# A change to a kernel

A Trainium2 kernel in Tile. Each change is traced through the code before it is run; then its result is given, and at the end why.

## The inputs

From the reference program:

~~~python
D_MODEL = 2048
BATCH = 1
SEQ = 512
DEPTH = 1
PLE_DIM = 256
A_HEADS = 16
A_KV_GROUPS = 4
A_REP = A_HEADS // A_KV_GROUPS
HEAD_DIM = 64
A_WIDTH = A_HEADS * HEAD_DIM
A_KV_WIDTH = A_KV_GROUPS * HEAD_DIM
CMP_LEN = 32
CMP_STRIDE = 16
CMP_RATIO = CMP_LEN // CMP_STRIDE
SEL_BLOCK = 64
SEL_TOP_N = 16
WINDOW = 512
Q_BLOCK = 128
FORCE_BONUS = 1000.0
B_WIDTH = D_MODEL // 2
B_GROUPS = 8
B_GROUP_DIM = B_WIDTH // B_GROUPS
B_CHUNK = 128
N_BRANCHES = 2
NEG = -1e30
EPS = 1e-6
IN_SPLITS = [A_WIDTH,
             6 * A_KV_WIDTH,
             3 * A_HEADS,
             A_WIDTH,
             2 * B_WIDTH,
             B_WIDTH,
             N_BRANCHES * D_MODEL]
IN_WIDTH = int(sum(IN_SPLITS))
SPLIT_IDX = [int(c) for c in np.cumsum(IN_SPLITS)[:-1]]
kernel_name = "hybrid_nsa_gmlp_gated_block"
_drawn_inputs = setup_inputs
def setup_inputs(seed: int = 0) -> dict:
    key = jax.random.key(seed)
    ks = jax.random.split(key, 24)
    f32 = jnp.float32
    nrm = lambda k, shape, sc: jax.random.normal(k, shape, f32) * sc
    L = DEPTH
    return {
        "x": nrm(ks[0], (BATCH, SEQ, D_MODEL), 1.0),
        "p": nrm(ks[1], (DEPTH, BATCH, SEQ, PLE_DIM), 1.0),
        "norm_g": 1.0 + nrm(ks[2], (L, D_MODEL), 0.05),
        "w_in": nrm(ks[3], (L, D_MODEL, IN_WIDTH), D_MODEL ** -0.5),
        "cmp_pe_k": nrm(ks[4], (L, CMP_LEN, HEAD_DIM), 0.1),
        "cmp_w1_k": nrm(ks[5], (L, CMP_LEN, HEAD_DIM, HEAD_DIM), (CMP_LEN * HEAD_DIM) ** -0.5),
        "cmp_w2_k": nrm(ks[6], (L, HEAD_DIM, HEAD_DIM), HEAD_DIM ** -0.5),
        "cmp_pe_v": nrm(ks[7], (L, CMP_LEN, HEAD_DIM), 0.1),
        "cmp_w1_v": nrm(ks[8], (L, CMP_LEN, HEAD_DIM, HEAD_DIM), (CMP_LEN * HEAD_DIM) ** -0.5),
        "cmp_w2_v": nrm(ks[9], (L, HEAD_DIM, HEAD_DIM), HEAD_DIM ** -0.5),
        "ln_v_g": 1.0 + nrm(ks[10], (L, B_WIDTH), 0.05),
        "ln_v_b": nrm(ks[11], (L, B_WIDTH), 0.02),
        "sgu_w": nrm(ks[12], (L, B_GROUPS, B_CHUNK, B_CHUNK), B_CHUNK ** -0.5),
        "sgu_b": 1.0 + nrm(ks[13], (L, B_GROUPS, B_CHUNK), 0.05),
        "w_up_a": nrm(ks[14], (L, A_WIDTH, D_MODEL), A_WIDTH ** -0.5),
        "w_up_b": nrm(ks[15], (L, B_WIDTH, D_MODEL), B_WIDTH ** -0.5),
        "w_out": nrm(ks[16], (L, D_MODEL, D_MODEL), D_MODEL ** -0.5),
        "w_ple": nrm(ks[17], (L, PLE_DIM, D_MODEL), PLE_DIM ** -0.5),
        "w_ple_gate": nrm(ks[18], (L, D_MODEL, D_MODEL), D_MODEL ** -0.5),
        "final_g": 1.0 + nrm(ks[19], (D_MODEL,), 0.05),
    }
def setup_inputs(seed=0):
    import zlib
    import numpy as np
    out = dict(_drawn_inputs(seed))
    spreads = {}
    factors = {'norm_g': 2.693,
     'cmp_pe_k': 8.0,
     'cmp_w1_k': 4.451,
     'cmp_w2_k': 4.421,
     'cmp_pe_v': 21.044,
     'ln_v_g': 8.0,
     'ln_v_b': 33.621,
     'sgu_b': 6.026}
    for name, (base, spread) in spreads.items():
        noise = np.random.default_rng([zlib.crc32(name.encode()), seed]).standard_normal(out[name].shape)
        drawn = base * np.exp(spread * noise) if base else spread * noise
        out[name] = __import__('jax').numpy.asarray(drawn.astype(out[name].dtype))
    for name, factor in factors.items():
        out[name] = (out[name] * factor).astype(out[name].dtype)
    return out
~~~

## The kernel

This version passes the check below. Parts that the changes do not touch are left out, as marked.

~~~python
import math
from collections import deque
from contextlib import ExitStack
from functools import partial
import numpy as np
import concourse.bass as bass
import concourse.tile as tile
from concourse import mybir
from concourse._compat import with_exitstack
from concourse.masks import make_identity
F32 = mybir.dt.float32
F32R = mybir.dt.float32r
# ... lines 13 to 16 left out
PSUM = bass.MemoryType.PSUM
P = 128
S = 512
D = 2048
TT = S // P
KT = D // P
HEADS = 16
GROUPS = 4
HD = 64
# ... lines 26 to 32 left out
    def __init__(self, name, kind, w, c0, cols, kt, act, evac, banks=None, tail=0, c2=None,
                 pairs=("15", "63", "7", "24"), after=None, made=None, order=None):
        self.name, self.kind, self.w, self.c0, self.cols, self.kt = name, kind, w, c0, cols, kt
        self.pairs, self.after, self.made, self.order = pairs, after, made, order
# ... lines 37 to 53 left out
def kernel_body(ctx: ExitStack, tc: tile.TileContext, x, p, norm_g, w_in,
# ... lines 55 to 65 left out
    acts = ctx.enter_context(tc.tile_pool(name="acts", bufs=1))
    psum = ctx.enter_context(tc.tile_pool(name="psum", bufs=2, space=PSUM))
    def bank(kind, name):
        return psum.tile([P, 512], F32, tag=kind, name=name)
# ... lines 70 to 81 left out
    ob_h = acts.tile([P, 8, S], F32R, name="ob_h")
    ob_l = acts.tile([P, 8, S], F32R, name="ob_l")
# ... lines 84 to 122 left out
    def split(hi, lo, src, scale=None, later=False):
        high(hi, src, scale)
        if later:
            deferred.append(lambda: low(hi, lo, src, scale))
        else:
            low(hi, lo, src, scale)
# ... lines 129 to 133 left out
    last_sub, before = [], []
# ... lines 135 to 145 left out
    def add_job(job):
        jobs.append(job)
        if job.kind == "S":
# ... lines 149 to 161 left out
            rows = {"b11": (0, job.c0), "b12": (0, c2), "b22": (half, c2), "b21": (half, job.c0)}
# ... lines 163 to 236 left out
    def split_to(i, more=1):
# ... lines 238 to 273 left out
    def gemm():
        si = 0
        for job in jobs:
            if job.kind == "S":
# ... lines 278 to 280 left out
                for p, j in products(job):
# ... lines 282 to 284 left out
                    hi, lo, _ = parts.pop(si)
                    si += 1
                    b = BANK_OF[p]
                    if b not in sets:
                        sets[b] = [bank(job.banks[b], f"ps_{job.name}{b}{t}") for t in range(2)]
                    for i in range(2):
                        k = 2 * j + i
                        st, sp = k == 0 and p in "152", k == half - 1
                        for t in range(2):
# ... lines 294 to 296 left out
                            nc.tensor.matmul(o, ah, hi[:, i], start=st, stop=False, skip_group_check=go)
                            nc.tensor.matmul(o, ah, lo[:, i], start=False, stop=False, skip_group_check=go)
                            nc.tensor.matmul(o, al, hi[:, i], start=False, stop=sp, skip_group_check=go)
# ... lines 300 to 310 left out
            if job.kind == "T":
                ps = bank("g", "ps_" + job.name)
            else:
                ps = [bank(b, f"ps_{job.name}{t}") for t, b in enumerate(job.banks)]
            k = 0
            while k < job.kt - job.tail:
# ... lines 317 to 320 left out
                hi, lo, _ = parts.pop(si)
                for j in range(n):
# ... lines 323 to 330 left out
                    else:
# ... lines 332 to 334 left out
                        for t in range(TT):
                            o, sl = ps[t][:, :job.cols], slice(t * P, t * P + P)
# ... lines 337 to 346 left out
            if job.tail:
# ... lines 348 to 350 left out
                for t in range(TT):
                    sl = slice(t * P, t * P + P)
                    for i, (hi, lo, _) in enumerate(wt):
# ... lines 354 to 367 left out
    def fill(n):
        for _ in range(n):
# ... lines 370 to 376 left out
    def o_row(ft, sl=slice(None)):
# ... lines 378 to 380 left out
    def kk(b, g):
        return g * 2 + b
    halves = slice(0, 64), slice(64, 128)
    def store_keys(st, b, a):
        for i, o in enumerate(st):
            for rows in halves:
                for src, g in zip(halves, (kk(b, 2 * a), kk(b, 2 * a + 1))):
                    nc.gpsimd.dma_start(key_dram[i][rows, g], o[src])
    def evac_kw(a):
        def f(ps):
            st = [stream.tile([P, S], F32R, tag=tag, name="kw" + tag, bufs=n) for tag, n in (("hi", 4), ("lo", 3))]
            split(*st, ps)
# ... lines 393 to 395 left out
    def mtile(tag, shape, dtype, name):
        return mix["pool"].tile(shape, dtype, tag=tag, name=name, bufs=2 if tag == "v" else 1)
    def evac_vw(ps):
        w = {}
        def part(t):
            def f():
                o = (quad["pool"].tile([P, GROUPS, 2 * HD], F32R, tag="hs", name="vw", bufs=3) if t > 1 else
                     mtile("v", [P, GROUPS, 2 * HD], F32R, "vw"))
                if t == 2:
                    w["g"] = mtile("g1", [P, TT, 48], F32, "gates")
                split(o[:, :, 0:HD], o[:, :, HD:], ps[t][:, :256].rearrange("p (g d) -> p g d", g=GROUPS), later=True)
                nc.scalar.activation(w["g"][:, t], ps[t][:, 256:304], AF.Tanh, scale=0.5)
                deferred.append(lambda: nc.gpsimd.dma_start(v_dram[:, 1, t], o))
            return f
        def last():
            g = w["g"]
            nc.vector.tensor_scalar(out=g, in0=g, scalar1=1.0, scalar2=0.5, op0=ALU.add, op1=ALU.mult)
            nc.gpsimd.dma_start(kvg_dram[:, 512:704], g.rearrange("p t c -> p (t c)"))
        background.extend([part(t) for t in (2, 3, 0, 1)] + [last])
    qs, pre = {}, {}
    def new_q(h):
        return pre["qs"][:, h % 6]
    def evac_q(ft):
        def f(ps):
            for hh in range(2):
                h = 2 * ft + hh
                sc = 0.125 / SLOPE[h]
                if ft == 0:
                    q = quad["pool"].tile([P, S], F32R, tag="hs", name="q", bufs=3) if hh else mtile("g0", [P, S], F32R, "q")
# ... lines 425 to 428 left out
                a = slice(64 * hh, 64 * hh + 64)
                b = slice(64 - 64 * hh, 128 - 64 * hh)
                def first(q=q, a=a, sc=sc):
                    high(q[a], ps[a], sc)
                def rest(q=q, a=a, b=b, sc=sc, h=h):
# ... lines 434 to 436 left out
                    else:
                        qs[h] = q
                if ft < 2:
                    first()
                    (later if hh else deferred.append)(rest)
                elif hh:
                    later(lambda first=first, rest=rest: (first(), deferred.append(rest)))
# ... lines 444 to 449 left out
    def evac_za(ft):
        def f(ps):
            parts = [slice(a, a + 256) for a in (256, 0) if (ft, a) in half_done]
# ... lines 453 to 458 left out
            def gate():
# ... lines 460 to 463 left out
                if len(parts) == 1:
                    a = 256 - parts[0].start
                    nc.gpsimd.tensor_copy(o_row(ft, slice(a, a + 256)), t[:, a:a + 256])
# ... lines 467 to 470 left out
    zs = "t", "t", "g", "g"
    pl_in, ple_t = {}, {}
    dram = ctx.enter_context(tc.tile_pool(name="dram", bufs=1, space=bass.MemoryType.DRAM))
    spill = dram.tile([S, D], F32, name="spill")
    ob_dram = dram.tile([P, 2, 8, S], F32R, name="ob_d")
    s3_dram = dram.tile([P, 2, 8, 256], F32R, name="s3_d")
    x12_dram = dram.tile([P, 2, 8, 256], F32R, name="x12_d")
    kv_dram = dram.tile([S, 1024], F32, name="kv_d")
    key_dram = [dram.tile([P, 8, S], F32R, name=f"key{i}_d") for i in range(2)]
    v_dram = dram.tile([P, 2, TT, GROUPS, 2 * HD], F32R, name="v_d")
    kvg_dram = dram.tile([P, 704], F32, name="kvg_d")
    def places_of(t):
        return (t[:, 0:256].rearrange("p (i g n) -> p i g n", i=2, g=GROUPS), t[:, 256:512].rearrange("p (g d) -> p g d", g=GROUPS),
                t[:, 512:704].rearrange("p (t c) -> p t c", t=TT))
    q_dram = dram.tile([P, 4, S], F32R, name="q_d")
    w1_dram = dram.tile([P, 8, 2, 2, 2, HD], F32R, name="w1_d")
    tok_dram = dram.tile([P, 8, 2, 260], F32R, name="tok_d")
    sob_dram = {pq: dram.tile([P, 2, 2, 4, 256], F32R, name=f"sob{pq}_d") for pq in ("56", "37")}
    ln_dram = dram.tile([P, 2, 1024], F32, name="ln_d")
    y_dram = dram.tile([S, D], F32, name="y_d")
    ws_dram = dram.tile([P, 8, P], F32, name="ws_d")
    def evac_ple(cg):
        def f(ps):
            o = pl_in["out"][:, cg]
            for t in ((0, 1, 2, 3), (2, 3, 0, 1))[cg % 4 == 2]:
                if "dddd dddd aaaa adad".split()[cg][t] == "a":
                    nc.scalar.copy(o[:, t], ps[t])
# ... lines 498 to 517 left out
    u_dram, vn_dram, zb_dram = (dram.tile([S, 1024], F32, name=n) for n in ("u_d", "vn_d", "zb_d"))
    def block(t, c):
        return slice(t * P, t * P + P), slice(c, c + 512)
    def later(f):
        deferred.append(lambda: deferred.append(f))
    def part_act(p, k, t):
        sl = slice(t * P, t * P + P)
        if p in "124":
            k, sl = k + 8 * (p != "1"), slice(t * P + 256 * (p == "4"), t * P + 256 * (p == "4") + P)
            return act_h(k, sl), act_l(k, sl)
        if p == "7":
            sl = slice(t * P + 256, t * P + 256 + P)
            return act_h(k, sl), act_l(k, sl)
        return sum_part(p, k, sl), sum_part(p, k, slice(t * P + 256, t * P + 256 + P))
    def evac_quad(final, place=None, tiles=True, minus=False, c21=None, swap=False):
        keep = {}
        def e(p, ps):
            if p in "156":
                tag, pool, bufs = {"15"[swap]: ("s1", quad["pool"], 2), "51"[swap]: ("hi", stream, 4), "6": ("lo", stream, 3)}[p]
                keep[p] = [pool.tile([P, 512], F32, tag=tag, name="keep" + p, bufs=bufs) for _ in range(2)]
                for t in range(2):
                    nc.scalar.copy(keep[p][t], ps[t])
            elif p in "372":
                other, row, c = {"3": ("6", 0, 512), "7": ("5", 2, 512), "2": ("1", 0, 0)}[p]
                for t in range(2):
# ... lines 543 to 548 left out
                    later(lambda o=o, t=t: final(row + t, c, o, o))
# ... lines 550 to 558 left out
    def final_vn(t, c, o, src):
# ... lines 560 to 563 left out
        later(rest)
# ... lines 565 to 575 left out
    def final_kv(t, c, o, src):
        if src is not o:
            nc.scalar.copy(o, src)
# ... lines 579 to 586 left out
    def ob_act(p, k, t):
# ... lines 588 to 590 left out
        return (o[:, k + (4 if p in "24" else 0), a:a + P] for o in (ob_h, ob_l))
# ... lines 592 to 594 left out
    gate_dram = [dram.tile([S, D], F32, name=f"gate{n}") for n in range(2)]
    def final_gate(n, c0):
        def f(t, c, o, src):
            nc.scalar.activation(o, src, AF.Tanh, scale=0.5)
            deferred.append(lambda: nc.scalar.dma_start(gate_dram[n][block(t, c0 + c)], o))
        return f
    def after_last(p, j):
        if j == 3 and p == "7":
            for q in range(2):
                for i, a in enumerate((act_h, act_l)):
                    nc.gpsimd.dma_start(a(slice(4 * q, 4 * q + 4), hi_t), x12_dram[:, i, 4 * q:4 * q + 4])
        elif j == 3 and p in "56":
            nc.gpsimd.dma_start(*((ob_h, key_dram[0]) if p == "5" else (ob_l, key_dram[1])))
# ... lines 608 to 613 left out
    def last_c21(t):
        return pre["c21"][:, t]
    for q, (c, n) in enumerate(((0, 0), (0, 1), (1024, 0), (1024, 1))):
        block_job(f"m{q}", w_in, C_M + D * n + c, evac_quad(final_gate(n, c), c21=last_c21 if q == 3 else None),
                  after=after_last if q == 3 else None)
    for s in "z0 q2 q3 z1 q4 q5 z2 q6 q7 z3 z4 z5 z6 z7".split():
# ... lines 620 to 627 left out
    def load_gate(n, cg, t, rows=(0, 4)):
        gate_tiles[n, cg] = t
        a, b = rows
# ... lines 631 to 721 left out
    def evac_last(ps, t):
# ... lines 723 to 743 left out
        def put(cg):
            c = slice(512 * cg, 512 * cg + 512)
            rows, o = out[t * P:t * P + P, c], x2_tiles[cg][:, t]
# ... lines 747 to 833 left out
    with tc.tile_pool(name="xin", bufs=4, side="right") as xin:
# ... lines 835 to 938 left out
    def sgu_items():
# ... lines 940 to 956 left out
        def mask(hf):
            def f():
                b = bank("g", "ps_w")
                for j in range(4):
                    nc.tensor.transpose(b[:, j * P:j * P + P], w["wn"][hf][:, j], ident)
                def store():
                    o = mtile(f"g{hf}", [P, 4, P], F32, "ws")
                    nc.vector.tensor_tensor(out=o, in0=b.rearrange("p (g t) -> p g t", g=4),
                                            in1=w["tri"].unsqueeze(1).to_broadcast([P, 4, P]), op=ALU.mult)
                    nc.gpsimd.dma_start(ws_dram[:, 4 * hf:4 * hf + 4], o)
# ... lines 967 to 969 left out
    def w1_items():
        t = {}
        def load(n, c):
            def f():
                t[n, c] = mtile("v", [P, 8, HD], F32, "w1r")
# ... lines 975 to 977 left out
        def parts(n, c):
            def f():
                st = [mtile(f"g{i}", [P, 8, HD], F32R, "w1p") for i in range(2)]
                def store():
                    for i, o in enumerate(st):
# ... lines 983 to 990 left out
    def conv_items():
        t = {}
        def load(i):
            def f():
                c = 512 + P * i if i < 4 else P * (i - 4)
                t[i] = mtile("v", [P, TT, P], F32, "kv")
# ... lines 997 to 999 left out
                for h in range(2):
                    for r in range(2):
                        nc.gpsimd.dma_start(t[i][:, 2 * h + r].rearrange("p (e d) -> p e d", e=2), kv_dram[
                            256 * h:256 * h + 256, c + HD * r:c + HD * r + HD].rearrange("(p e) d -> p e d", e=2))
            return f
        def turn(i):
            def f():
                b = bank("g", "ps_kv")
                for j in range(TT):
                    nc.tensor.transpose(b[:, j * P:j * P + P], t[i][:, j if i >= 4 else 2 * (j % 2) + j // 2], ident)
                st = [mtile(f"g{j}", [P, S], F32R, "kvp") for j in range(2)]
# ... lines 1011 to 1021 left out
        def values_load(a):
            def f():
                t["v", a] = mtile("v", [P, 2, 256], F32, "vs")
                nc.gpsimd.dma_start(t["v", a], kv_dram[256 * a:256 * a + 256, 256:512].rearrange("(t p) c -> p t c", p=P))
            return f
        def values_parts(i):
            def f():
                o = mtile(f"g{i % 2}", [P, GROUPS, 2 * HD], F32R, "vsp")
                split(o[:, :, 0:HD], o[:, :, HD:], t["v", i // 2][:, i % 2].rearrange("p (g d) -> p g d", g=GROUPS), later=True)
                deferred.append(lambda: nc.gpsimd.dma_start(v_dram[:, 0, i], o))
            return f
        def pe_load():
            t["pe"] = mtile("v", [NCMP, 2, 2, HD], F32, "pe")
            for n, pe in enumerate((pe_k, pe_v)):
                for i in range(2):
                    nc.gpsimd.dma_start(t["pe"][:, n, i], pe)
        def pe_turn():
            b = bank("g", "ps_pe")
            for n in range(2):
                nc.tensor.transpose(b[:, NCMP * n:NCMP * n + NCMP], t["pe"][:, n].rearrange("l i d -> l (i d)"), ident[:NCMP, :NCMP])
            st = [mtile(f"g{j}", [P, 8, 4], F32R, "pep") for j in range(2)]
            def rest():
                for n in range(2):
                    src = b[:, NCMP * n:NCMP * n + NCMP].rearrange("p (s o e) -> p e o s", s=2, o=8)
                    for e, rows in enumerate(halves):
                        h, l = (o[rows, :, 2 * n:2 * n + 2] for o in st)
                        nc.vector.tensor_copy(h, src[rows, e])
                        nc.vector.tensor_tensor(out=l, in0=src[rows, e], in1=h.bitcast(F32), op=ALU.subtract)
                for j, o in enumerate(st):
# ... lines 1051 to 1056 left out
    def chain_items():
        t = {}
        def load(o):
            t[o] = [mtile("v", [P, 260], F32R, "tok") for _ in range(2)] + [mtile(f"g{o % 2}", [P, 2, 2, P], F32R, "w1")]
# ... lines 1061 to 1063 left out
        def step(o):
            def f():
                if o == 0:
                    t["hid"] = [bank("g", f"ps_hid{i}")[:, :260] for i in range(2)]
# ... lines 1068 to 1076 left out
        def first():
            t["h0"] = mtile("g0", [P, 260], F32, "h0")
            nc.scalar.copy(t["h0"], t["hid"][0])
            t["w2"] = mtile("g1", [P, 2, HD], F32, "w2")
            for n, w2 in enumerate((w2_k, w2_v)):
                for i in range(2):
                    nc.gpsimd.dma_start(t["w2"][64 * n:64 * n + 64, i], w2)
        def second():
            y, c = t["y"], t["c"] = mtile("v", [P, 2, P], F32, "y"), mtile("w", [P, 1], F32, "c")
            for n, rows in enumerate(halves):
                a, q, s0, pc = t["h0"][rows], t["hid"][1][rows], 128 * n, 256 + 2 * n
                nc.vector.tensor_tensor(out=c[rows], in0=a[:, pc:pc + 1], in1=q[:, pc + 1:pc + 2], op=ALU.add)
                nc.vector.scalar_tensor_tensor(out=y[rows, 0], in0=a[:, s0:s0 + 128], scalar=c[rows],
                                               in1=q[:, s0 + 1:s0 + 129], op0=ALU.add, op1=ALU.add)
        def third():
            nc.scalar.activation(t["y"][:, 1], t["y"][:, 0], AF.Tanh, scale=0.5)
        def fourth():
            y = t["y"]
            h = t["h"] = mtile("v", [P, GROUPS, 4, NCMP], F32, "h")
            nc.vector.scalar_tensor_tensor(out=y[:, 0], in0=y[:, 1], scalar=1.0, in1=y[:, 0], op0=ALU.add, op1=ALU.mult)
            for r in range(4):
                nc.vector.tensor_scalar(out=h[:, :, r], in0=y[:, 0].rearrange("p (g n) -> p g n", g=GROUPS),
                                        scalar1=0.5, scalar2=None, op0=ALU.mult)
        def fifth():
            h, w2, (lo_r, up_r) = t["h"], t["w2"], halves
            b = t["kc"] = bank("g", "ps_kc")
            nc.tensor.matmul(b[:, :128], w2[lo_r].rearrange("e i f -> e (i f)"), h[lo_r, :, 0], start=True, stop=True)
            b = t["vc"] = bank("g", "ps_vc")
            for g in range(GROUPS):
                nc.tensor.matmul(b[:, g * HD:g * HD + HD], h[up_r, g].rearrange("e r n -> e (r n)"), w2[up_r, 0],
                                 start=True, stop=True)
        def sixth():
            o = mtile("g0", [P, 2, GROUPS, NCMP], F32R, "kcp")
            v = mtile("g1", [P, GROUPS * HD], F32, "vcp")
            split(o[:, 0], o[:, 1], t["kc"][:, :128].rearrange("p (g n) -> p g n", g=GROUPS))
            nc.vector.tensor_copy(v, t["vc"][:, :256])
            nc.gpsimd.dma_start(kvg_dram[:, 0:256], o.rearrange("p i g n -> p (i g n)").bitcast(F32))
            nc.gpsimd.dma_start(kvg_dram[:, 256:512], v)
        items = [lambda: load(0), nothing, nothing]
        for o in range(8):
            items += [step(o), nothing, nothing]
        return items + [first, nothing, second, third, nothing, fourth, nothing, fifth, nothing, sixth]
    pe_items, kv_items = conv_items()
    background.extend(sgu_items() + w1_items() + pe_items)
    state["pops"] = 1
    finish("kv")
    background.extend(kv_items)
    finish("u")
# ... lines 1125 to 1135 left out
    def group(g):
        w = {}
        cols = slice(g * P, g * P + P)
# ... lines 1139 to 1141 left out
        def first():
            grab("v", vn_dram, "v", 2)
            grab("u", u_dram, "g0", 1)
            w["ln"] = mix["pool"].tile([P, 2, P], F32, tag="g1", name="ln")
# ... lines 1146 to 1148 left out
        def norm():
# ... lines 1150 to 1152 left out
            def affine():
                for i, op in enumerate((ALU.mult, ALU.add)):
                    nc.vector.tensor_tensor(out=v, in0=v, in1=w["ln"][:, i].unsqueeze(1).to_broadcast([P, TT, P]), op=op)
            deferred.append(affine)
        def second():
            grab("z", zb_dram, "g1", 1)
        def spatial():
            if g < 4:
                held["a"] = bank(quad["spare"], "ps_sv")
# ... lines 1162 to 1170 left out
        def turn():
            if g < 4:
                held["b"] = bank(quad["spare"], "ps_ob")
# ... lines 1174 to 1176 left out
            def store():
                if g < 4:
                    o = mix["pool"].tile([P, 2, 256], F32R, tag="v", name="ob", bufs=2)
                    split(o[:, 0], o[:, 1], b[:, :256], 0.5)
                    nc.gpsimd.dma_start(ob_dram[:, :, g, :256], o)
                    return
                h, l = (mix["pool"].tile([P, S], F32R, tag="v", name="ob" + n_, bufs=2) for n_ in "hl")
                split(h, l, b, 0.5)
                for i, o in enumerate((h, l)):
# ... lines 1186 to 1188 left out
    def halves_sums(g):
        w = {}
        def sums():
            f2, o = (mix["pool"].tile([P, S], F32, tag=tag, name="sob") for tag in ("g1", "g0"))
# ... lines 1193 to 1203 left out
        def part(pq):
            def f():
# ... lines 1206 to 1208 left out
                def second():
                    nc.vector.tensor_tensor(out=o.bitcast(F32R), in0=o, in1=h.bitcast(F32), op=ALU.subtract)
                    for i, t in enumerate((h, o.bitcast(F32R))):
# ... lines 1212 to 1218 left out
    background.extend(items)
    state["pops"] = 1.16
    def first_places():
        assert not background
        ph_mix.close()
        close_quad("b11")
        pool = ph_pre.enter_context(tc.tile_pool(name="pre", bufs=1, side="right"))
        pre["qs"] = pool.tile([P, 6, S], F32R, name="qs")
        qs.update((h, new_q(h)) for h in range(4))
        nc.gpsimd.dma_start(pre["qs"][:, 0:4], q_dram)
        kvg = pool.tile([P, 704], F32, name="kvg")
        nc.gpsimd.dma_start(kvg, kvg_dram)
        pre["kc"], pre["vc"], pre["gates"] = places_of(kvg)
        pre["vcb"] = pool.tile([P, 2, P], F32, name="vcb")
        kcp = pre["kcp"] = pool.tile([P, 2, 224], F32R, name="kcp")
        b0 = pre["b0"] = pool.tile([P, S], F32, name="b0")
        c0 = pre["c0"] = pool.tile([P, TT, NCMP], F32, name="c0")
        cm = pre["cm"] = pool.tile([P, NCMP], F32, name="cm")
        nc.gpsimd.memset(kcp.bitcast(F32), 0.0)
        nc.gpsimd.memset(pre["vcb"], 0.0)
    def masks():
        b0, c0, cm = pre["b0"], pre["c0"], pre["cm"]
        nc.gpsimd.iota(b0, pattern=[[1, S]], base=-384, channel_multiplier=-1, allow_small_or_imprecise_dtypes=True)
        nc.gpsimd.affine_select(out=b0, in_=b0, pattern=[[-1, S]], compare_op=ALU.is_ge, fill=MASKED,
                                base=384, channel_multiplier=1)
        nc.gpsimd.iota(c0, pattern=[[-P, TT], [16, NCMP]], base=31, channel_multiplier=-1,
                       allow_small_or_imprecise_dtypes=True)
        nc.gpsimd.affine_select(out=c0, in_=c0, pattern=[[P, TT], [-16, NCMP]], compare_op=ALU.is_ge, fill=MASKED,
                                base=-31, channel_multiplier=1)
        nc.gpsimd.memset(cm, 1.0)
        nc.gpsimd.affine_select(out=cm, in_=cm, pattern=[[-16, NCMP]], compare_op=ALU.is_ge, fill=0.0,
                                base=-31, channel_multiplier=1)
    def last_places():
        close_quad("b12")
        pool = ph_c21.enter_context(tc.tile_pool(name="pre_c", bufs=1, side="right"))
        pre["c21"] = pool.tile([P, 2, S], F32, name="c21")
    ph_pre, ph_c21 = ExitStack(), ExitStack()
    finish("m3")
    for _ in range(4):
        flush()
    close_quad("pool")
    o32 = [new_s4(q, F32) for q in range(2)]
    ph_c21.close()
    vt = ph_pre.enter_context(tc.tile_pool(name="pre_v", bufs=1, side="right")).tile([P, 2, TT, GROUPS, 2 * HD], F32R, name="vt")
    kc, vc, gates, kcp, vcb, b0, c0, cm = (pre[n] for n in "kc vc gates kcp vcb b0 c0 cm".split())
    fill(8)
    ph_b = ph_ab.enter_context(ExitStack())
    att = ph_b.enter_context(tc.tile_pool(name="att", bufs=1))
    tmp_pool.update(p=att, tag="zt", n=1)
    slots = []
    for ft in range(8):
        slots += [(ft, 3, (0,)), (ft, 3, (1,)), (ft, 2, (0,)), (ft, 2, (1,)), (ft, 1, (0, 1)), (ft, 0, (0, 1))]
    prob, obank, oc_t, pct_t = {}, {}, {}, {}
    def scores(s):
        ft, i, br = slots[s]
        finish(f"q{ft}")
        flush()
        while not {2 * ft, 2 * ft + 1} <= qs.keys():
            flush()
        g, n = ft // 2, (i + 1) * P
        st = att.tile([P, 2, 2, 2], F32, tag="st", name="st", bufs=6)
        pts = []
        for hh in range(2):
            h = 2 * ft + hh
            b = bank("s", "ps_s")
            q = qs[h][:, i * P:i * P + P]
            o = b[:, :len(br) * n].rearrange("p (b n) -> p b n", b=len(br))
            s0 = kk(br[0], g)
            nc.tensor.matmul(o, q, ob_h[:, s0:s0 + len(br), :n], start=True, stop=False)
            nc.tensor.matmul(o, q, ob_l[:, s0:s0 + len(br), :n], start=False, stop=True)
            pt = att.tile([P, S], F32, tag="prob", name="prob", bufs=6)
            for j in range(len(br)):
                nc.vector.tensor_tensor_reduce(
                    out=pt[:, j * n:j * n + n], in0=o[:, j], in1=b0[:, 512 - n:], scale=-SLOPE[h], scalar=3.0e38,
                    op0=ALU.add, op1=ALU.min, accum_out=st[:, 0, j, hh:hh + 1])
            pts.append(pt)
        def exps():
            for hh in range(2):
                for j in range(len(br)):
                    sl = pts[hh][:, j * n:j * n + n]
                    nc.scalar.activation(sl, sl, AF.Exp, bias=st[:, 0, j, hh:hh + 1], scale=-1.0,
                                         accum_out=st[:, 1, j, hh:hh + 1])
        deferred.append(lambda: deferred.append(exps))
        prob[s] = (pts, st)
    def weigh(s):
        ft, i, br = slots[s]
        n, nb = (i + 1) * P, len(br)
        pts, st = prob[s]
        nc.vector.reciprocal(st[:, 1, :nb], st[:, 1, :nb])
        gv = gates[:, i].rearrange("p (b h) -> p b h", b=3)[:, 1 + br[0]:1 + br[0] + nb, 2 * ft:2 * ft + 2]
        nc.vector.tensor_tensor(out=st[:, 0, :nb], in0=st[:, 1, :nb], in1=gv, op=ALU.mult)
        for hh in range(2):
            for j in range(nb):
                sl = pts[hh][:, j * n:j * n + n]
                nc.vector.tensor_scalar(out=sl, in0=sl, scalar1=st[:, 0, j, hh:hh + 1], scalar2=None, op0=ALU.mult)
    def blocks(s):
        ft, i, br = slots[s]
# ... lines 1316 to 1318 left out
        for j in range(len(br)):
# ... lines 1320 to 1324 left out
    def transpose_probs(s, bi):
        ft, i, br = slots[s]
        n = (i + 1) * P
        pts, _ = prob[s]
        bl = blocks(s)[bi]
        b = bank("t", "ps_t")
        for e, (j, k) in enumerate(bl):
            for hh in range(2):
                c = j * n + k * P
                nc.tensor.transpose(b[:, (2 * e + hh) * P:(2 * e + hh + 1) * P], pts[hh][:, c:c + P], ident)
        w = 256 * len(bl)
        hi = att.tile([P, S], F32R, tag="pth", name="pth", bufs=3)
        lo = att.tile([P, S], F32R, tag="ptl", name="ptl", bufs=3)
        split(hi[:, :w], lo[:, :w], b[:, :w], later=True)
        moved[s, bi] = (hi, lo)
    def values(s, bi):
        ft, i, br = slots[s]
        g = ft // 2
        bl = blocks(s)
        hi, lo = moved.pop((s, bi))
        if i % 2 == 1 and br[0] == 0 and bi == 0:
            obank[ft, i // 2] = bank("o", "ps_o")
        o = obank[ft, i // 2][:, (i % 2) * 256:(i % 2) * 256 + 256]
        for e, (j, k) in enumerate(bl[bi]):
            w = vt[:, br[j], k, g]
            first = br[j] == 0 and bi == 0 and e == 0
            last = br[j] == 1 and bi == len(bl) - 1 and e == len(bl[bi]) - 1
            nc.tensor.matmul(o, w, hi[:, e * 256:e * 256 + 256], start=first, stop=False)
            nc.tensor.matmul(o, w, lo[:, e * 256:e * 256 + 256], start=False, stop=last)
        if i % 2 == 0 and br[-1] == 1 and bi == len(bl) - 1:
            fold(ft, i // 2)
    def fold(ft, hf):
        o = obank.pop((ft, hf)).rearrange("p (i h q) -> p i h q", i=2, h=2)
        dst = o_row(ft, slice(256 * hf, 256 * hf + 256))
        gated = (ft, 256 * hf) in half_done
        tf = att.tile([P, S], F32, tag="zt", name="fold")[:, :256] if gated else dst
        half_done.add((ft, 256 * hf))
        t = tf.rearrange("p (i q) -> p i q", i=2)
        nc.scalar.copy(t[0:64], o[64:128, :, 0])
        nc.scalar.copy(t[64:128], o[0:64, :, 1])
        def add():
            nc.vector.tensor_tensor(out=t[0:64], in0=t[0:64], in1=o[0:64, :, 0], op=ALU.add)
            nc.vector.tensor_tensor(out=t[64:128], in0=t[64:128], in1=o[64:128, :, 1], op=ALU.add)
            nc.gpsimd.tensor_tensor(out=tf, in0=tf, in1=oc_t[ft][:, 256 * hf:256 * hf + 256], op=ALU.add)
            if gated:
                nc.gpsimd.tensor_tensor(out=dst, in0=dst, in1=tf, op=ALU.mult)
        later(add)
    def cmp_keys(g):
        for j in range(2):
            nc.gpsimd.tensor_copy(kcp[:, j, 96:128], kc[:, j, g])
    def cmp_scores(g):
        for ft in (2 * g, 2 * g + 1):
            finish(f"q{ft}")
            flush()
        while not {2 * ft, 2 * ft + 1} <= qs.keys():
            flush()
        b = bank("s", "ps_c")
        for r in range(4):
            for j in range(2):
                nc.tensor.matmul(b, kcp[:, j, 96 - 32 * r:224 - 32 * r], qs[4 * g + r],
                                 start=r == 0 and j == 0, stop=r == 3 and j == 1)
        t = att.tile([P, S], F32, tag="ct", name="ct")
        nc.scalar.copy(t, b)
        pct_t["s"] = t
    def cmp_softmax(g):
        b = bank("s", "ps_c")
        for i in range(TT):
            nc.tensor.transpose(b[:, i * P:i * P + P], pct_t["s"][:, i * P:i * P + P], ident)
        c = att.tile([P, TT, 4, NCMP], F32, tag="ct", name="cs")
        st = att.tile([P, 2, TT, 4], F32, tag="cst", name="cst", bufs=2)
        nc.scalar.copy(c, b.rearrange("p (i r n) -> p i r n", i=TT, r=4))
# ... lines 1396 to 1398 left out
        def shift():
            nc.vector.tensor_tensor(out=c, in0=c, in1=c0.unsqueeze(2).to_broadcast([P, TT, 4, NCMP]), op=ALU.add)
# ... lines 1401 to 1409 left out
        pct_t["c"] = (c, st)
    def cmp_weigh(g):
        c, st = pct_t["c"]
        nc.vector.tensor_reduce(out=st[:, 0], in_=c, axis=AX.X, op=ALU.add)
        nc.vector.reciprocal(st[:, 0], st[:, 0])
        nc.vector.tensor_tensor(out=st[:, 1], in0=st[:, 0], in1=gates[:, :, 4 * g:4 * g + 4], op=ALU.mult)
        nc.gpsimd.tensor_tensor(out=c, in0=c, in1=st[:, 1].unsqueeze(3).to_broadcast([P, TT, 4, NCMP]), op=ALU.mult)
        nc.gpsimd.tensor_tensor(out=c[:, 0], in0=c[:, 0], in1=cm.unsqueeze(1).to_broadcast([P, 4, NCMP]), op=ALU.mult)
    def cmp_transpose(g):
        c, _ = pct_t["c"]
        b = bank("s", "ps_c")
        for i in range(TT):
            nc.tensor.transpose(b[:, i * P:i * P + P], c[:, i].rearrange("p r n -> p (r n)"), ident)
        t = att.tile([P, S], F32, tag="pct", name="pct")
        nc.scalar.copy(t, b)
        pct_t["p"] = t
        for r in range(4):
            nc.gpsimd.tensor_copy(vcb[32 * r:32 * r + 32, r // 2, (r % 2) * HD:(r % 2) * HD + HD],
                                  vc[32 * r:32 * r + 32, g])
    def cmp_values(ft):
        b = bank("s", "ps_c")
        nc.tensor.matmul(b, vcb[:, ft % 2], pct_t["p"], start=True, stop=True)
        t = att.tile([P, S], F32, tag="oc", name="oc")
        nc.scalar.copy(t, b)
        oc_t[ft] = t
    def load_ob(g):
        k = slice(2 * g, 2 * g + 2)
        for i, o in enumerate((ob_h, ob_l)):
            if g < 2:
                nc.gpsimd.dma_start(o[:, k, lo_t], ob_dram[:, i, k, lo_t])
                nc.gpsimd.dma_start(o[:, k, hi_t], sob_dram["56"][:, 0, i, k])
            else:
                nc.gpsimd.dma_start(o[:, k], ob_dram[:, i, k])
    def add_half(i):
        o, src = made_adds[i]
# ... lines 1445 to 1448 left out
    for f, u in zip((cmp_scores, cmp_softmax, cmp_weigh, cmp_transpose), (4, 3, 4, 8)):
        for _ in range(u):
# ... lines 1451 to 1455 left out
    for s in range(n + 3):
# ... lines 1457 to 1466 left out
            events.append((cmp_transpose, ft // 2))
        events += vq[:1]
        late = []
        if s < n:
            if ft % 2 == 1 and ft < 7 and j == 3:
                events.append((cmp_keys, (ft + 1) // 2))
            if ft % 2 == 1 and ft < 7 and j == 5:
                events.append((cmp_scores, (ft + 1) // 2))
            if ft % 2 == 0 and ft > 0 and j in (1, 3):
                events.append(({1: cmp_softmax, 3: cmp_weigh}[j], ft // 2))
            if j == (3 if ft % 2 else 5):
                late.append((cmp_values, ft))
            if ft % 2 == 1 and j == 5:
                events.append((load_ob, ft // 2))
            if s % 6 == 1:
                events.append((add_half, s // 6))
        events += tq[1:] + late + vq[1:]
        share = per_period / sum(e[0] not in off_pe for e in events)
        for e in events:
            if e[0] not in off_pe:
                flush()
            e[0](*e[1:])
# ... lines 1489 to 1507 left out
    def gate_pieces(i, hooks):
        def third(rows):
            if not rows[0]:
                gate_places["a"] = place("h3", F32)
            load_gate(1, i + 2, gate_places["a"], rows)
        def first(rows):
            if not rows[0]:
                gate_places["b"] = quad["more"].tile([P, TT, 512], F32, tag="gates", name="gates_b")
            load_gate(1, i, gate_places["b"], rows)
        for hook, f, rows in zip(hooks, (third, third, first, first), ((0, 2), (2, 4)) * 2):
            after_up[hook] = partial(f, rows)
# ... lines 1519 to 1524 left out
    for p, tag in zip("15637", ("h2", "l2", "h0", "l0", "h1")):
        new_slot(p, tag)
    def oa_chunk(c):
        f1, f2 = o_row(c), o_row(c + 4)
        w = {}
        def put(src, q, scale=0.5):
            split(oa_slot[q][:, 0, c], oa_slot[q][:, 1, c], src, scale, later=True)
# ... lines 1532 to 1547 left out
    def oa_rest(c):
        f2 = o_row(c + 4)
        for q, sl in (("2", lo_t), ("4", hi_t)):
            split(oa_slot[q][:, 0, c], oa_slot[q][:, 1, c], f2[:, sl], 0.5, later=True)
# ... lines 1552 to 1557 left out
    def turn_items(cg, banks):
        def turn(j):
            def f():
                if j == 0:
                    for i in "hl":
                        new_part(i, cg)
                pair = [bank(banks[i], "ps_m") for i in range(2)]
                for i, b in enumerate(pair):
# ... lines 1566 to 1568 left out
                for i, b in enumerate(pair):
                    k = 4 * cg + j + i
                    split(act_h(k), act_l(k), b, 0.5, later=True)
            return f
        return [turn(0), nothing, turn(2), nothing]
    gate_places = [o[:, 4 * n:4 * n + 4].bitcast(F32) for o in (ob_h, ob_l) for n in range(2)]
    for _ in range(3):
# ... lines 1576 to 1607 left out
    def turn_x2(cg, banks, dest, n, third=None):
        for j in (0, 2):
            pair = [bank(banks[i], "ps_x2") for i in range(2)]
            for i, b in enumerate(pair):
# ... lines 1612 to 1614 left out
            for i, b in enumerate(pair):
                dest(j + i, b)
            if third:
                third(slice(4 * cg + j, 4 * cg + j + 2), pair)
            fill(n)
    def third_sum(places):
        def f(k, pair):
            o, hi, lo = places()
            for i, b in enumerate(pair):
                nc.scalar.copy(o[:, i], b[:, hi_t])
            def store():
                for i, t in enumerate((hi, lo)):
# ... lines 1627 to 1726 left out
    for _ in range(3):
# ... lines 1728 to 1769 left out
~~~

## The check

Each version is built for the chip and then run in the instruction-level simulator with its race detector on. The run must end, and the outputs must be finite and agree with the reference within bounds. A version can fail by a data race, a semaphore race, a deadlock, NaN or inf, wrong values, a read of memory that it has not written, or a refusal by the build. The simulator fills memory that was never written with NaN and refuses most reads of bytes that still belong to an earlier tile. Tile gives a tile its slot at its first write; tiles of one tag take their slots in the order in which the code first writes them, while other ready work may be reordered; a deadlock over slots is found when the kernel is built.

## Change 1, to the kernel above

~~~diff
--- before.py
+++ after.py
@@ -410,7 +410,7 @@
         def last():
             g = w["g"]
             nc.vector.tensor_scalar(out=g, in0=g, scalar1=1.0, scalar2=0.5, op0=ALU.add, op1=ALU.mult)
-            nc.gpsimd.dma_start(kvg_dram[:, 512:704], g.rearrange("p t c -> p (t c)"))
+            nc.gpsimd.dma_start(kg_dram[:, 256:448], g.rearrange("p t c -> p (t c)"))
         background.extend([part(t) for t in (2, 3, 0, 1)] + [last])
     qs, pre = {}, {}
     def new_q(h):
@@ -478,10 +478,10 @@
     kv_dram = dram.tile([S, 1024], F32, name="kv_d")
     key_dram = [dram.tile([P, 8, S], F32R, name=f"key{i}_d") for i in range(2)]
     v_dram = dram.tile([P, 2, TT, GROUPS, 2 * HD], F32R, name="v_d")
-    kvg_dram = dram.tile([P, 704], F32, name="kvg_d")
+    kg_dram = dram.tile([P, 448], F32, name="kg_d")
+    vc_dram = dram.tile([P, GROUPS, 2 * HD], F32R, name="vc_d")
     def places_of(t):
-        return (t[:, 0:256].rearrange("p (i g n) -> p i g n", i=2, g=GROUPS), t[:, 256:512].rearrange("p (g d) -> p g d", g=GROUPS),
-                t[:, 512:704].rearrange("p (t c) -> p t c", t=TT))
+        return (t[:, 0:256].rearrange("p (i g n) -> p i g n", i=2, g=GROUPS), t[:, 256:448].rearrange("p (t c) -> p t c", t=TT))
     q_dram = dram.tile([P, 4, S], F32R, name="q_d")
     w1_dram = dram.tile([P, 8, 2, 2, 2, HD], F32R, name="w1_d")
     tok_dram = dram.tile([P, 8, 2, 260], F32R, name="tok_d")
@@ -1107,11 +1107,11 @@
                                  start=True, stop=True)
         def sixth():
             o = mtile("g0", [P, 2, GROUPS, NCMP], F32R, "kcp")
-            v = mtile("g1", [P, GROUPS * HD], F32, "vcp")
+            v = mtile("g1", [P, GROUPS, 2 * HD], F32R, "vcp")
             split(o[:, 0], o[:, 1], t["kc"][:, :128].rearrange("p (g n) -> p g n", g=GROUPS))
-            nc.vector.tensor_copy(v, t["vc"][:, :256])
-            nc.gpsimd.dma_start(kvg_dram[:, 0:256], o.rearrange("p i g n -> p (i g n)").bitcast(F32))
-            nc.gpsimd.dma_start(kvg_dram[:, 256:512], v)
+            split(v[:, :, 0:HD], v[:, :, HD:], t["vc"][:, :256].rearrange("p (g d) -> p g d", g=GROUPS))
+            nc.gpsimd.dma_start(kg_dram[:, 0:256], o.rearrange("p i g n -> p (i g n)").bitcast(F32))
+            nc.gpsimd.dma_start(vc_dram, v)
         items = [lambda: load(0), nothing, nothing]
         for o in range(8):
             items += [step(o), nothing, nothing]
@@ -1226,16 +1226,16 @@
         pre["qs"] = pool.tile([P, 6, S], F32R, name="qs")
         qs.update((h, new_q(h)) for h in range(4))
         nc.gpsimd.dma_start(pre["qs"][:, 0:4], q_dram)
-        kvg = pool.tile([P, 704], F32, name="kvg")
-        nc.gpsimd.dma_start(kvg, kvg_dram)
-        pre["kc"], pre["vc"], pre["gates"] = places_of(kvg)
-        pre["vcb"] = pool.tile([P, 2, P], F32, name="vcb")
+        kg = pool.tile([P, 448], F32, name="kg")
+        nc.gpsimd.dma_start(kg, kg_dram)
+        pre["kc"], pre["gates"] = places_of(kg)
+        pre["vc"] = pool.tile([P, GROUPS, 2 * HD], F32R, name="vc")
+        nc.gpsimd.dma_start(pre["vc"], vc_dram)
         kcp = pre["kcp"] = pool.tile([P, 2, 224], F32R, name="kcp")
         b0 = pre["b0"] = pool.tile([P, S], F32, name="b0")
         c0 = pre["c0"] = pool.tile([P, TT, NCMP], F32, name="c0")
         cm = pre["cm"] = pool.tile([P, NCMP], F32, name="cm")
         nc.gpsimd.memset(kcp.bitcast(F32), 0.0)
-        nc.gpsimd.memset(pre["vcb"], 0.0)
     def masks():
         b0, c0, cm = pre["b0"], pre["c0"], pre["cm"]
         nc.gpsimd.iota(b0, pattern=[[1, S]], base=-384, channel_multiplier=-1, allow_small_or_imprecise_dtypes=True)
@@ -1260,7 +1260,7 @@
     o32 = [new_s4(q, F32) for q in range(2)]
     ph_c21.close()
     vt = ph_pre.enter_context(tc.tile_pool(name="pre_v", bufs=1, side="right")).tile([P, 2, TT, GROUPS, 2 * HD], F32R, name="vt")
-    kc, vc, gates, kcp, vcb, b0, c0, cm = (pre[n] for n in "kc vc gates kcp vcb b0 c0 cm".split())
+    kc, vc, gates, kcp, b0, c0, cm = (pre[n] for n in "kc vc gates kcp b0 c0 cm".split())
     fill(8)
     ph_b = ph_ab.enter_context(ExitStack())
     att = ph_b.enter_context(tc.tile_pool(name="att", bufs=1))
@@ -1268,7 +1268,7 @@
     slots = []
     for ft in range(8):
         slots += [(ft, 3, (0,)), (ft, 3, (1,)), (ft, 2, (0,)), (ft, 2, (1,)), (ft, 1, (0, 1)), (ft, 0, (0, 1))]
-    prob, obank, oc_t, pct_t = {}, {}, {}, {}
+    prob, obank, pct_t = {}, {}, {}
     def scores(s):
         ft, i, br = slots[s]
         finish(f"q{ft}")
@@ -1352,6 +1352,7 @@
             nc.tensor.matmul(o, w, hi[:, e * 256:e * 256 + 256], start=first, stop=False)
             nc.tensor.matmul(o, w, lo[:, e * 256:e * 256 + 256], start=False, stop=last)
         if i % 2 == 0 and br[-1] == 1 and bi == len(bl) - 1:
+            cmp_values(ft, i // 2)
             fold(ft, i // 2)
     def fold(ft, hf):
         o = obank.pop((ft, hf)).rearrange("p (i h q) -> p i h q", i=2, h=2)
@@ -1365,7 +1366,6 @@
         def add():
             nc.vector.tensor_tensor(out=t[0:64], in0=t[0:64], in1=o[0:64, :, 0], op=ALU.add)
             nc.vector.tensor_tensor(out=t[64:128], in0=t[64:128], in1=o[64:128, :, 1], op=ALU.add)
-            nc.gpsimd.tensor_tensor(out=tf, in0=tf, in1=oc_t[ft][:, 256 * hf:256 * hf + 256], op=ALU.add)
             if gated:
                 nc.gpsimd.tensor_tensor(out=dst, in0=dst, in1=tf, op=ALU.mult)
         later(add)
@@ -1420,18 +1420,15 @@
         b = bank("s", "ps_c")
         for i in range(TT):
             nc.tensor.transpose(b[:, i * P:i * P + P], c[:, i].rearrange("p r n -> p (r n)"), ident)
-        t = att.tile([P, S], F32, tag="pct", name="pct")
-        nc.scalar.copy(t, b)
-        pct_t["p"] = t
-        for r in range(4):
-            nc.gpsimd.tensor_copy(vcb[32 * r:32 * r + 32, r // 2, (r % 2) * HD:(r % 2) * HD + HD],
-                                  vc[32 * r:32 * r + 32, g])
-    def cmp_values(ft):
-        b = bank("s", "ps_c")
-        nc.tensor.matmul(b, vcb[:, ft % 2], pct_t["p"], start=True, stop=True)
-        t = att.tile([P, S], F32, tag="oc", name="oc")
-        nc.scalar.copy(t, b)
-        oc_t[ft] = t
+        pct_t["p"] = [att.tile([P, S], F32R, tag="pc" + i, name="pc" + i) for i in "hl"]
+        split(*pct_t["p"], b, later=True)
+    def cmp_values(ft, hf):
+        o = obank[ft, hf].rearrange("p (i h q) -> p i h q", i=2, h=2)
+        for hh in range(2):
+            r = 32 * (2 * (ft % 2) + hh)
+            for t in pct_t["p"]:
+                nc.tensor.matmul(o[:, :, hh], vc[r:r + 32, ft // 2], t[r:r + 32, 256 * hf:256 * hf + 256].rearrange(
+                    "p (i q) -> p i q", i=2), start=False, stop=True, skip_group_check=True)
     def load_ob(g):
         k = slice(2 * g, 2 * g + 2)
         for i, o in enumerate((ob_h, ob_l)):
@@ -1474,8 +1471,6 @@
                 events.append((cmp_scores, (ft + 1) // 2))
             if ft % 2 == 0 and ft > 0 and j in (1, 3):
                 events.append(({1: cmp_softmax, 3: cmp_weigh}[j], ft // 2))
-            if j == (3 if ft % 2 else 5):
-                late.append((cmp_values, ft))
             if ft % 2 == 1 and j == 5:
                 events.append((load_ob, ft // 2))
             if s % 6 == 1:
~~~

### Trace

1. The hunks in order.
 - `last` in `evac_vw`: the gates go to `kg_dram[:, 256:448]` instead of `kvg_dram[:, 512:704]`.
 - DRAM tiles: `kvg_dram` [P, 704] becomes `kg_dram` [P, 448] plus `vc_dram` [P, 4, 128] F32R. `places_of` returns two views.
 - `sixth`: `v` (tag `g1`) becomes [P, 4, 128] F32R, filled by `split` from bank `t["vc"]`, with two stores.
 - `first_places`: tile `kg` and its load, tile `vc` and its load; `vcb` and its memset go.
 - The unpacking line loses `vcb` and `vc`; `oc_t` goes.
 - `values`: `cmp_values(ft, i // 2)` is called before `fold`.
 - `fold`: the gpsimd add of `oc_t` goes.
 - `cmp_transpose`: tags `pch`, `pcl` replace `pct`; the copies into `vcb` go.
 - `cmp_values`: four matmuls with K=32 into the `o` bank, `start=False`.
 - Schedule: the `late` event goes.

2. Names and shapes of the DRAM path. The keys fill `kg_dram[:, 0:256]` (2·4·32 = 256) and the gates fill 256:448 (4·48 = 192). Both are stored before `nc.gpsimd.dma_start(kg, kg_dram)`, which follows `assert not background`. `vc_dram` is written in `sixth` and loaded in `first_places`, F32R on both sides. The unpacking line reads `kc vc gates kcp vcb b0 c0 cm` before and `kc vc gates kcp b0 c0 cm` after; `vc` therefore stays bound, which corrects step 1: only `vcb` is lost.

3. Space. In `pre`: 704·4 + 256·4 = 3840 bytes before, 448·4 + 512·4 = 3840 after. In `att`: `pct` and `oc`, 2048 each, are replaced by `pch` and `pcl`, 2048 each. Tag `g1` now holds 2048 bytes for `vcp`, but `mtile(f"g{hf}", [P, 4, P], F32, "ws")` already needs 2048 there. No growth.

4. Who writes `pct_t["p"]` before it is read? `split(*pct_t["p"], b, later=True)` issues the high part at once and defers the low part. For g=0 this runs in the loop over `(cmp_scores, cmp_softmax, cmp_weigh, cmp_transpose)` ahead of the slots. For later groups the event follows `cmp_weigh` (j=3 of an even `ft`) and is appended before `vq[:1]`, with `flush()` before each event that is not in `off_pe`. The exact condition and the lag of `vq` are left out. The loop `range(n + 3)` suits a lag of 3: `values` of (ft, j=3) then runs in the next row tile's j=0, after the transpose, and the last use by the old group, (ft odd, j=5), runs at j=2 of the next group, before the new tiles. The printed lines are consistent; the hidden condition is not settled.

5. Arithmetic of the four matmuls. `o` is [P, 2, 2, 128]; `o[:, :, hh]` is [128, 2, 128]. `vc[r:r + 32, ft // 2]` is [32, 128], high in columns 0–63 and low in 64–127. The right side is [32, 2, 128] for queries 256·hf onward. For ft=0: r = 0 and 32; for ft=1: r = 64 and 96. `fold` adds partitions 0–63 to 64–127, so high and low of the values are summed. Heads and queries agree with the layout `(r n)` that `cmp_transpose` gives. The shapes are right.

6. Legality. The Trainium skill (TensorE: Matmul & The Clock Gate) allows row positions at 0/32/64/96, so r=96 is a named start. The operands share the same start partition. The output starts at partition 0. No refusal follows from these lines.

7. Row tiles in one bank. For ft=0 the matmuls at r=0 and r=32 are neighbours on TensorE and both write the same bank over all four quadrants. The Trainium skill (PSUM — Partial Sum Buffer) states that different row tiles cannot access one bank at the same time, and that it is up to software to ensure synchronization between them. Here nothing between the two hh trips waits. This is a hazard on the chip; whether the simulator's detector models overlap of row tiles is not shown. It is possible, not certain.

8. Do the `start=False` matmuls find the bits set? Trace the bank `obank[0, 1]`.
 - Slot (0, 3, (0,)): `i % 2 == 1 and br[0] == 0 and bi == 0` takes the bank; `o` is columns 256:512. `first` is true for j=0, bi=0, e=0: `start=True` clears the bits of the whole bank, then sets columns 256:512. The following matmuls add there.
 - Slot (0, 3, (1,)): `first` is false throughout; columns 256:512 go on adding and finish.
 - Slot (0, 2, (0,)): `o` is columns 0:256. `first = br[j] == 0 and bi == 0 and e == 0` is true again, so `start=True` goes to the same 2 KiB bank. By the same PSUM page this clears the bits of the whole bank on the written quadrants, not only of the addressed columns. M is 128, so all four quadrants are covered. Bits of 256:512 are now clear, data intact; bits of 0:256 are set.
 - Slot (0, 2, (1,)): adds to 0:256 only. `i % 2 == 0 and br[-1] == 1` then calls `cmp_values(0, 1)`.

9. `cmp_values(0, 1)`, hh=0: the output is columns 0:128 and 256:384. The first matmul, with `pch` and `start=False`, adds on 0:128 (bits set) but overwrites 256:384 (bits clear), then sets them. The `pcl` matmul adds on both. For hh=1 the output is 128:256 and 384:512: adds on the first, overwrites the second. Thus the whole selected and window result of query tile i=3 is replaced by the compressed branch alone.

10. Does the other half behave alike? For `obank[0, 0]`: slot (0, 1, (0, 1)) takes the bank and starts on columns 256:512; slot (0, 0, (0, 1)) issues `start=True` on 0:256 and clears the bits of 256:512; `cmp_values(0, 0)` overwrites tile i=1. The same happens for ft=4 and ft=7, as the slot list is identical per `ft`. Nothing between the second start and `cmp_values` writes columns 256:512.

11. Why the old order was unharmed: the odd tile was finished before the even tile's start, and clearing bits leaves data; `fold` only read it, and the compressed part was added from `oc_t` on gpsimd. The new write is the first to rely on those bits. `skip_group_check=True` turns off a check that could have spoken, so no refusal comes from there.

12. Size of the error. Tiles 1 and 3 are half of the 512 queries, in all 16 heads; there two of the three gated branches vanish. The values stay finite, since the compressed result is an ordinary product. The loss goes through the gate, `w_up_a` and onward into the output, far above rounding.

13. Weighing. The clearing of bits by the second `start=True` in step 8 is certain on every schedule, because matmuls keep program order. The row tile overlap of step 7 is possible and depends on the detector. The deferred low part of step 4 rests on unseen lines. The forecast is a completed run with finite, wrong values in query tiles 1 and 3.

Verdict before the run: it gives wrong values (chance of passing: 4 in 100).

### Result

The version failed with a data race.

~~~text
PsumBankConflict: PSUM bank conflict (core 0): PE WRITE(ps_o_6582) and the earlier PE WRITE(ps_o_6582) both use PSUM bank 0, partitions 0-31, and nothing orders them: the earlier instruction is PE instruction #3664 and engine PE is only synchronized with PE instructions through #3630. PSUM collision: two Tensor Engine matmuls from different row tiles (stationary operands at SBUF partitions 0 and 32, tiling mode 32x128) write the same PSUM bank quadrant (partitions 0-127 and 0-127) without ordering. The PE array runs different row tiles of one tiling mode concurrently; on trn2 this is NRT error 1004 (PSUM_COLLISION) at 4 or more fp32 columns per matmul and silently wrong sums at 1-2 columns.
Prior Instruction I-6789 :  PE Matmult out=[dt.float32@ps_o_6582_set:[[512, 128], [256, 2], [1, 128]]] in=[dt.float32r@pcl_6430_set+256:[[512, 32], [1, 256]], dt.float32r@vc_6100_set:[[512, 32], [1, 128]]] start_tensor_calc=False stop_tensor_calc=True tile_size=(32, 128) tile_position=(0, 0) 
Current Instruction I-6790 :  PE Matmult out=[dt.float32@ps_o_6582_set+128:[[512, 128], [256, 2], [1, 128]]] in=[dt.float32r@pch_6429_set+16640:[[512, 32], [1, 256]], dt.float32r@vc_6100_set+16384:[[512, 32], [1, 128]]] start_tensor_calc=False stop_tensor_calc=True tile_size=(32, 128) tile_position=(32, 0) 
~~~

## Trying a fix

Step 7 found this: I-6789 (`pcl`, row tile 0) and I-6790 (`pch`, row tile 32) both write bank `ps_o_6582`, unordered. The repair needs K=128 weights zero outside `r`. Step 8's bit clearing is mended too: `start` belongs only on the odd tile's first matmul.

~~~diff
--- before.py
+++ after.py
@@ -1230,6 +1230,6 @@
         nc.gpsimd.dma_start(kg, kg_dram)
         pre["kc"], pre["gates"] = places_of(kg)
-        pre["vc"] = pool.tile([P, GROUPS, 2 * HD], F32R, name="vc")
-        nc.gpsimd.dma_start(pre["vc"], vc_dram)
+        pre["vcb"] = pool.tile([P, 4, 2 * HD], F32R, name="vcb")
+        nc.gpsimd.memset(pre["vcb"].bitcast(F32), 0.0)
         kcp = pre["kcp"] = pool.tile([P, 2, 224], F32R, name="kcp")
         b0 = pre["b0"] = pool.tile([P, S], F32, name="b0")
@@ -1261,5 +1261,5 @@
     ph_c21.close()
     vt = ph_pre.enter_context(tc.tile_pool(name="pre_v", bufs=1, side="right")).tile([P, 2, TT, GROUPS, 2 * HD], F32R, name="vt")
-    kc, vc, gates, kcp, b0, c0, cm = (pre[n] for n in "kc vc gates kcp b0 c0 cm".split())
+    kc, vcb, gates, kcp, b0, c0, cm = (pre[n] for n in "kc vcb gates kcp b0 c0 cm".split())
     fill(8)
     ph_b = ph_ab.enter_context(ExitStack())
@@ -1348,8 +1348,9 @@
         for e, (j, k) in enumerate(bl[bi]):
             w = vt[:, br[j], k, g]
-            first = br[j] == 0 and bi == 0 and e == 0
+            first = i % 2 == 1 and br[j] == 0 and bi == 0 and e == 0
             last = br[j] == 1 and bi == len(bl) - 1 and e == len(bl[bi]) - 1
-            nc.tensor.matmul(o, w, hi[:, e * 256:e * 256 + 256], start=first, stop=False)
-            nc.tensor.matmul(o, w, lo[:, e * 256:e * 256 + 256], start=False, stop=last)
+            go = i % 2 == 0
+            nc.tensor.matmul(o, w, hi[:, e * 256:e * 256 + 256], start=first, stop=False, skip_group_check=go)
+            nc.tensor.matmul(o, w, lo[:, e * 256:e * 256 + 256], start=False, stop=last, skip_group_check=go)
         if i % 2 == 0 and br[-1] == 1 and bi == len(bl) - 1:
             cmp_values(ft, i // 2)
@@ -1423,10 +1424,12 @@
         pct_t["p"] = [att.tile([P, S], F32R, tag="pc" + i, name="pc" + i) for i in "hl"]
         split(*pct_t["p"], b, later=True)
+        for r in range(4):
+            nc.gpsimd.dma_start(vcb[32 * r:32 * r + 32, r], vc_dram[32 * r:32 * r + 32, g])
     def cmp_values(ft, hf):
         o = obank[ft, hf].rearrange("p (i h q) -> p i h q", i=2, h=2)
         for hh in range(2):
-            r = 32 * (2 * (ft % 2) + hh)
+            r = 2 * (ft % 2) + hh
             for t in pct_t["p"]:
-                nc.tensor.matmul(o[:, :, hh], vc[r:r + 32, ft // 2], t[r:r + 32, 256 * hf:256 * hf + 256].rearrange(
+                nc.tensor.matmul(o[:, :, hh], vcb[:, r], t[:, 256 * hf:256 * hf + 256].rearrange(
                     "p (i q) -> p i q", i=2), start=False, stop=True, skip_group_check=True)
     def load_ob(g):
~~~

With K=128 there is one row tile, and zero weights drop the other heads. `vcb` takes the 2048 bytes of `vc`. One `start` per bank clears it; the even tile overwrites clear bits, and the compressed part adds everywhere. The even tile carries `skip_group_check`, as the change's own accumulations do, since its group opens without `start`. Risks are the unseen lag of `cmp_transpose` against `vq`, the deferred low part, and four new loads per group. A pass is likelier than not. Chance of passing: 77 in 100.

The patched version passed the check.

The pass confirms that the patched version meets no race and that its values agree; it was not run on a chip. The patch cures the fault and gives up the change's unpadded `vc`: a zero-padded `vcb` returns. "The repair needs K=128 weights" is too strong, since an ordering wait between the row tiles would also answer the message. No run tested the `start` hunk or the even tile's `skip_group_check` alone.

## Why change 1 failed

The deciding rule comes from the Trainium skill's PSUM page and from the message: different row tiles may not write one bank at the same time, and software must order them. Before the change, one K=128 matmul per `ft` on the zero-padded `vcb` wrote its own bank. A chip would be harmed: each matmul writes 256 columns, past the 4 at which the message gives error 1004.

The trace in hindsight. Step 7 found the right pair and rule, then closed with "It is possible, not certain", assuming the detector might not model row tiles. Step 13 ranked it below the clearing of bits, and its forecast of a completed run with wrong values was false: the check failed at the race.

The printed code already held what was needed: adjacent K=32 matmuls at r = 0 and 32, one `obank`, no wait. The check runs with its race detector on and lists a data race among the failures. The race is met at the first `cmp_values`, while wrong values appear only when outputs are compared.

Steps 8 to 10 hold by the PSUM page's rule, but no run showed that second fault alone. The patched version lacks it: `start=True` goes only to the odd tile's first matmul, so the even tile no longer clears the bits of columns 256:512.

To carry over. When a matmul is cut to K=32 or K=64 slices of one tiling mode at different start partitions, check that the slices do not write the same PSUM bank quadrant without an ordering wait or an explicit drain. Disjoint columns and TensorE queue order do not make it safe, and the race detector reports it before values are compared.
